# A change to a kernel

A Trainium2 kernel in Tile. Each change is traced through the code before it is run; then its result is given, and at the end why.

## The inputs

From the reference program:

~~~python
D_MODEL = 1024
BATCH = 1
SEQ = 2048
DEPTH = 1
CHUNK = 64
D_MIX = D_MODEL
D_MLSTM = D_MIX // 2
D_S5 = D_MIX - D_MLSTM
MLSTM_HEADS = 4
MLSTM_HEAD_DIM = D_MLSTM // MLSTM_HEADS
CONV_WIDTH = 4
S5_GROUP = 16
S5_GROUPS = D_S5 // S5_GROUP
S5_STATE = 64
PLE_DIM = 256
N_EXPERT_GROUPS = 4
EXPERTS_PER_GROUP = 8
N_EXPERTS = N_EXPERT_GROUPS * EXPERTS_PER_GROUP
TOP_K = 2
D_EXPERT = D_MODEL // 2
MOE_BLOCK = 128
D_IN = 3 * D_MLSTM + 2 * MLSTM_HEADS + D_S5
DEEPNORM_ALPHA = (2 * DEPTH) ** 0.25
DEEPNORM_BETA = (8 * DEPTH) ** -0.25
EPS = 1e-5
kernel_name = 'hybrid_mlstm_s5_hmoe_deepnorm'
_first_inputs = setup_inputs
_narrow_inputs = setup_inputs
~~~

The reference program's inputs, by name, type and shape:

~~~text
x: float32 [1, 2048, 1024]
p: float32 [1, 1, 2048, 256]
w_in: float32 [1, 1024, 2056]
conv_w: float32 [1, 4, 512]
conv_b: float32 [1, 512]
w_q: float32 [1, 4, 128, 128]
w_k: float32 [1, 4, 128, 128]
b_i: float32 [1, 4]
b_f: float32 [1, 4]
mh_g: float32 [1, 512]
lam_re: float32 [1, 32, 64]
lam_im: float32 [1, 32, 64]
log_dt: float32 [1, 32]
b_re: float32 [1, 32, 64, 16]
b_im: float32 [1, 32, 64, 16]
c_re: float32 [1, 32, 16, 64]
c_im: float32 [1, 32, 16, 64]
d_skip: float32 [1, 32, 16]
w_glu: float32 [1, 512, 512]
b_glu: float32 [1, 512]
s5_g: float32 [1, 512]
w_out: float32 [1, 1024, 1024]
ln1_g: float32 [1, 1024]
ln1_b: float32 [1, 1024]
w_grp: float32 [1, 1024, 4]
b_grp: float32 [1, 4]
w_rt: float32 [1, 1024, 32]
b_rt: float32 [1, 32]
w_eg: float32 [1, 32, 1024, 512]
w_eu: float32 [1, 32, 1024, 512]
w_ed: float32 [1, 32, 512, 1024]
ln2_g: float32 [1, 1024]
ln2_b: float32 [1, 1024]
w_pg: float32 [1, 1024, 1024]
b_pg: float32 [1, 1024]
w_pp: float32 [1, 256, 1024]
ple_g: float32 [1, 1024]
~~~

## The kernel

This version passes the check below. Parts that the changes do not touch are left out, as marked.

~~~python
from contextlib import ExitStack
import concourse.bass as bass
import concourse.tile as tile
from concourse import mybir
from concourse._compat import with_exitstack
F32 = mybir.dt.float32
F32R = mybir.dt.float32r
BF16 = mybir.dt.bfloat16
FP16 = mybir.dt.float16
I32 = mybir.dt.int32
AF = mybir.ActivationFunctionType
OP = mybir.AluOpType
AX = mybir.AxisListType
PSUM = bass.MemoryType.PSUM
DRAM = bass.MemoryType.DRAM
S = 2048
D = 1024
DM = 512
H = 4
DH = 128
NT = 16
E = 32
ALPHA = 2.0 ** 0.25
EPS = 1e-5
PI = 3.141592653589793
class K:
    pass
def psum(k, ctx, **bufs):
    k.pb = bufs
    k.psp = ctx.enter_context(k.tc.tile_pool(name="ps", bufs=1, reuse_waits="tile", space=PSUM))
def ptile(k, tag, shape):
    return k.psp.tile(shape, F32, name=tag, tag=tag, bufs=k.pb[tag])
def split(nc, k, hi, lo, src):
    return (nc.scalar.activation(hi, src, AF.Copy),
            nc.vector.tensor_tensor(lo, src, hi.bitcast(F32), OP.subtract))
def after(k, ctx, insts):
    for i in insts:
        ctx.enter_context(k.tc.issue_after(i.ins))
def mm3(nc, ps, l, r, start, stop):
    nc.tensor.matmul(ps, lhsT=l[0], rhs=r[0], start=start, stop=False)
    nc.tensor.matmul(ps, lhsT=l[0], rhs=r[1], start=False, stop=False)
    nc.tensor.matmul(ps, lhsT=l[1], rhs=r[0], start=False, stop=stop)
def bcast_row(ap, n, parts=128):
    return bass.AP(tensor=ap.tensor, offset=ap.offset, ap=[[0, parts], [1, n]])
# ... lines 45 to 50 stand in the diff
def weight_tile(k, shape, name):
    return k.sb.tile([128, 2] + shape, F32R, name=name, tag="W", bufs=NW)
def weight_units(k, src, kcs, n, per, raw, gain=None):
    nc = k.nc
    units = [weight_tile(k, [per, n], "wsp") for u in range(0, kcs, per)]
    m = max(1, 1024 // n)
    def emit():
        for c in range(0, kcs, m):
            r = raw([128, m, n])
            nc.sync.dma_start(r, src[:, c:c + m, :])
            for j in range(m):
                w = units[(c + j) // per]
# ... lines 63 to 65 left out
                else:
                    gc = gain[:, c + j:c + j + 1]
                    nc.scalar.activation(hi, r[:, j], AF.Copy, scale=gc)
                    nc.vector.scalar_tensor_tensor(lo, r[:, j], gc, hi.bitcast(F32), OP.mult, OP.subtract)
                yield
    def get(kc, a=0, b=n):
        w = units[kc // per]
        return w[:, 0, kc % per, a:b], w[:, 1, kc % per, a:b]
# ... lines 74 to 82 left out
def load_x(k, src, t):
    nc = k.nc
    raw = k.s5.tile([128, 8, 128], F32, name="xraw", tag="xrw", bufs=XR)
    nc.sync.dma_start(raw, src[t])
    xs = k.s5.tile([128, 2, 8, 128], F32R, name="xsp", tag="xs", bufs=2)
    split(nc, k, xs[:, 0], xs[:, 1], raw)
    return xs
def load_x3(k, ins, p, g, tag):
    nc = k.nc
    x = weight_tile(k, [8, 256], "x3")
    for a in range(2):
        raw = p.tile([128, 8, 128], F32, name=tag, tag=tag, bufs=XR if tag == "xrw" else 2)
        nc.sync.dma_start(raw, ins["xt"][2 * g + a])
        split(nc, k, x[:, 0, :, 128 * a:128 * a + 128], x[:, 1, :, 128 * a:128 * a + 128], raw)
    return x
def proj_tile(k, xs, getw, pieces):
    nc = k.nc
    out = []
    for a, b in pieces:
        ps = ptile(k, "mm", [128, 512])
        for kc in range(8):
            mm3(nc, ps[:, 0:b - a], (xs[:, 0, kc], xs[:, 1, kc]), getw(kc, a, b), kc == 0, kc == 7)
# ... lines 105 to 113 left out
def s5_prepare(k, ins):
    nc, sb = k.nc, k.s5
    v = nc.vector
    def small(name, n=16):
        return sb.tile([128, n], F32, name=name, bufs=1)
    prm = sb.tile([128, 3, 16], F32, name="s5prm", bufs=1)
    nc.scalar.dma_start(prm, ins["s5prm"])
    bre = sb.tile([128, 2, 16, 16], F32, name="s5b", bufs=1)
    nc.scalar.dma_start(bre, ins["s5b"])
    cre = k.s5c = sb.tile([128, 2, 16, 16], F32, name="s5c", bufs=1)
    nc.scalar.dma_start(cre, ins["s5c"])
    dcol = k.s5d = sb.tile([32, 16], F32, name="s5d", bufs=1)
    nc.scalar.dma_start(dcol, ins["s5d"])
    eye = k.s5eye = sb.tile([32, 16], F32, name="s5eye", bufs=1)
# ... lines 128 to 147 left out
    cs = sb.tile([128, 2, 16], F32, name="cs", bufs=1)
# ... lines 149 to 154 left out
    P = k.s5P = sb.tile([128, 2, 16, 17], F32, name="s5P", bufs=1)
    tmp = [sb.tile([128, 16, 8], F32, name=f"ptmp{i}", bufs=1) for i in range(4)]
# ... lines 157 to 167 left out
    for j in range(4):
        n = sb.tile([128, 2, 16], F32, name=f"cs{j}", bufs=1)
# ... lines 170 to 196 left out
    bb = k.s5bb = sb.tile([128, 2, 16, 16], F32, name="s5bb", bufs=1)
    t4 = [sb.tile([128, 16, 16], F32, name=f"btmp{i}", tag=f"s5tmp{i}", bufs=1) for i in range(4)]
    crb, cib = (a.unsqueeze(2).to_broadcast([128, 16, 16]) for a in (cr, ci))
    cmul(nc, v, bb[:, 0], bb[:, 1], crb, cib, bre[:, 0], bre[:, 1], t4)
    blk = k.s5blk = sb.tile([128, 2, 16, 32], F32, name="s5blk", bufs=1)
    v.memset(blk, 0.0)
    for g in range(2):
        pp = slice(64 * g, 64 * g + 64)
# ... lines 205 to 207 left out
    ph = k.s5ph = sb.tile([128, 2, 16, 128], F32, name="s5ph", bufs=1)
# ... lines 209 to 213 left out
    while n < 127:
        m = min(n, 127 - n)
        if n == 1:
            t = [sb.tile([128, 16, 64], F32, name=f"pht{i}", tag="T4", bufs=8) for i in range(4)]
# ... lines 218 to 223 left out
def s5_tables(k, q, T):
    nc, sb = k.nc, k.s5
    pr = slice(2 * q, 2 * q + 2)
    P, bb, cc = k.s5P, k.s5bb, k.s5c
    shp = [128, 2, 16, 16]
    wt = sb.tile([128, 2, 2, 256], F32, name="wt", tag="T4", bufs=8)
    tmp = [sb.tile([128, 2, 17, 16], F32, name=f"tmp{i}", tag=f"s5tmp{i}", bufs=1) for i in range(4)]
# ... lines 231 to 238 left out
    T.w = sb.tile([128, 2, 2, 2, 128], F32, name="w", tag="T4", bufs=8)
    for a in range(2):
        ps = ptile(k, "tr", [128, 2, 2, 128])
# ... lines 242 to 244 left out
        nc.scalar.activation(T.w[:, a], ps, AF.Copy)
        yield
    T.ca = sb.tile([128, 2, 2, 272], F32, name="ca", tag="T4", bufs=8)
# ... lines 248 to 250 left out
    gs = sb.tile([32, 2, 368], F32, name="gs", bufs=1)
    nc.vector.memset(gs[:, :, 0:112], 0.0)
    ps = ptile(k, "st", [128, 2, 256])
# ... lines 254 to 257 left out
    nc.scalar.activation(gs[:, :, 112:368], ps[0:32], AF.Copy)
# ... lines 259 to 264 left out
    T.tp = sb.tile([128, 2, 2, 256], F32, name="tp", tag="T4", bufs=8)
    base = k.gd[q]
    for kk in range(8):
        src = bass.AP(tensor=base.tensor, offset=base.offset + 16 * kk,
                      ap=[[368, 16], [16 * 368, 4], [1, 256]])
        nc.sync.dma_start(T.tp[16 * kk:16 * kk + 16].rearrange("p a g n -> p (a g) n"), src)
    yield
def s5_main(k, q, T):
    nc, sb = k.nc, k.s5
    v = nc.vector
    z = sb.tile([128, 16, 64], F32, name="z", tag="T4", bufs=8)
    nc.sync.dma_start(z, k.zd[:, :, 64 * q:64 * q + 64])
    yield
    zg = sb.tile([128, 4, 256], F32, name="zg", tag="T4", bufs=8)
    nc.scalar.activation(zg.rearrange("p g (t c) -> p g t c", c=16),
                         z.rearrange("p t (g c) -> p g t c", c=16), AF.Copy)
    yield
    u = sb.tile([128, 4, 2, 128], F32, name="u", tag="T4", bufs=8)
    for a in range(2):
        ps = ptile(k, "tr", [128, 2, 2, 128])
# ... lines 285 to 288 left out
        nc.scalar.activation(u[:, 2 * a:2 * a + 2], ps, AF.Copy)
        yield
    L = sb.tile([128, 2, 2, 128], F32, name="L", bufs=1)
    for a in range(2):
        ps = ptile(k, "st", [128, 2, 128])
# ... lines 294 to 301 left out
    t = [sb.tile([128, 2, 128], F32, name=f"t{i}", bufs=1) for i in range(4)]
    X = sb.tile([128, 2, 2, 128], F32, name="X", bufs=1)
# ... lines 304 to 310 left out
    Y = sb.tile([128, 2, 2, 128], F32, name="Y", bufs=1)
    for c in range(2):
        for a in range(2):
            v.tensor_tensor_scan(Y[:, c, a], k.s5r16[:, 2 * q + a:2 * q + a + 1].to_broadcast([128, 128]),
                                 X[:, c, a], 0.0, OP.mult, OP.add)
    yield
    S_ = sb.tile([128, 2, 2, 128], F32, name="S", bufs=1)
    v.memset(S_[:, :, :, 0:1], 0.0)
    n = 127
    v.tensor_tensor(t[0][:, :, 0:n], Y[:, 0, :, 0:n], ph[:, 0, :, 0:n], OP.mult)
    v.tensor_tensor(t[1][:, :, 0:n], Y[:, 1, :, 0:n], ph[:, 1, :, 0:n], OP.mult)
    v.tensor_tensor(t[2][:, :, 0:n], Y[:, 0, :, 0:n], ph[:, 1, :, 0:n], OP.mult)
    v.tensor_tensor(t[3][:, :, 0:n], Y[:, 1, :, 0:n], ph[:, 0, :, 0:n], OP.mult)
# ... lines 324 to 326 left out
    gy = sb.tile([128, 16, 64], F32, name="gy", tag="T4", bufs=8)
    ps = ptile(k, "yb", [128, 2, 2, 256])
# ... lines 329 to 364 left out
def phase1(k, ins):
    nc = k.nc
    with ExitStack() as ctx:
        psum(k, ctx, mm=2, tr=2, st=2, yb=1)
        k.s5 = ctx.enter_context(k.tc.tile_pool(name="s5", bufs=1, reuse_waits="tile"))
        def raw(s):
            return k.s5.tile(s, F32, name="wraw", tag="xrw", bufs=XR)
# ... lines 372 to 429 left out
def glu_stream(k, ins, p, raw):
# ... lines 431 to 436 left out
    def load(t):
        G[t] = p.tile([128, 512], F32, name="g", bufs=3)
        nc.sync.dma_start(G[t], k.gyd[128 * t:128 * t + 128])
    def tr(t):
        ps = ptile(k, "tr", [128, 4, 128])
        for c in range(4):
            nc.tensor.transpose(ps[:, c], G[t][:, 128 * c:128 * c + 128], k.ident)
        GT[t] = p.tile([128, 2, 4, 128], F32R, name="gt", bufs=2)
        split(nc, k, GT[t][:, 0], GT[t][:, 1], ps)
# ... lines 446 to 449 left out
    for t in range(NT):
# ... lines 451 to 455 left out
        ps = ptile(k, "mm", [128, 512])
# ... lines 457 to 461 left out
        nc.scalar.activation(zb, zb, AF.Tanh, scale=0.5)
        s2 = p.tile([128, 512], F32, name="s2", bufs=2)
        v.scalar_tensor_tensor(s2, zb, 1.0, G[t], OP.add, OP.mult)
        sq = p.tile([128, 2], F32, name="sq", bufs=2)
        nc.scalar.activation(zb, s2, AF.Square, accum_out=sq[:, 0:1])
        v.tensor_scalar(sq[:, 0:1], sq[:, 0:1], 1.0 / 512, 4 * EPS, OP.mult, OP.add)
        nc.gpsimd.tensor_tensor(sq[:, 1:2], sq[:, 0:1], k.mhalf[:, 0:1], OP.pow)
        yield
        nc.scalar.activation(s2, s2, AF.Copy, scale=sq[:, 1:2])
        nc.scalar.dma_start(k.ysd[128 * t:128 * t + 128], s2)
        yield
def gate_prep(k, ins, p):
# ... lines 474 to 480 left out
    ps = ptile(k, "tr", [128, 2, 128])
# ... lines 482 to 487 left out
    nc.scalar.activation(ea, ea, AF.Exp, scale=-1.0)
# ... lines 489 to 509 left out
    pr = ptile(k, "tr", [128, 2, 128])
# ... lines 511 to 522 left out
    pm = ptile(k, "tr", [128, 2, 128])
# ... lines 524 to 526 left out
    pm2 = ptile(k, "tr", [128, 2, 128])
# ... lines 528 to 532 left out
    nc.scalar.activation(bc, bc, AF.Exp, scale=-1.0)
    yield
    pt = ptile(k, "tr", [128, 2, 128])
# ... lines 536 to 540 left out
def mlstm_pass(k, ins):
    nc, v = k.nc, k.nc.vector
    with ExitStack() as ctx:
        psum(k, ctx, mm=4, tr=2, yb=1)
        gp = ctx.enter_context(k.tc.tile_pool(name="gl", bufs=1, reuse_waits="tile"))
        p = ctx.enter_context(k.tc.tile_pool(name="ml", bufs=1, reuse_waits="tile"))
# ... lines 547 to 554 left out
        for a, sc in ((0, 0.5), (1, 0.5 * DH ** -0.5)):
            r, sl = wqr[:, 4 * a:4 * a + 4], slice(4 * a, 4 * a + 4)
            nc.scalar.activation(wq[:, 0, sl], r, AF.Copy, scale=sc)
            v.scalar_tensor_tensor(wq[:, 1, sl], r, sc, wq[:, 0, sl].bitcast(F32), OP.mult, OP.subtract)
        X, UM, Q, KT = {}, {}, {}, {}
        k.mix = Mix(k, ins)
        def load(g):
            X[g] = load_x3(k, ins, p, g, "x3r")
# ... lines 563 to 569 left out
        def um(g):
            UM[g] = k.pre.tile([128, H, 259], F32, name="um", tag="xn", bufs=2)
# ... lines 572 to 576 left out
            for h in range(H):
                ps = ptile(k, "mm", [128, 512])
                for kc in range(8):
                    wh, wl = get_um(kc, 128 * h, 128 * h + 128)
                    mm3(nc, ps[:, 0:256], (wh, wl), (X[g][:, 0, kc], X[g][:, 1, kc]), kc == 0, kc == 7)
                nc.scalar.activation(UM[g][:, h, 3:259], ps[:, 0:256], AF.Copy)
# ... lines 583 to 588 left out
            nc.scalar.activation(c2, acc, AF.Tanh, scale=0.5)
# ... lines 590 to 593 left out
        def qk(g):
# ... lines 595 to 597 left out
            for h in range(H):
                ps = ptile(k, "mm", [128, 2, 256])
                for a in range(2):
                    mm3(nc, ps[:, a], (wq[:, 0, 4 * a + h], wq[:, 1, 4 * a + h]),
                        (cs[:, 0, h], cs[:, 1, h]), True, True)
                nc.scalar.activation(qk_[:, :, h], ps, AF.Copy)
                yield
        def chunk(j):
# ... lines 606 to 614 left out
            nc.sync.dma_start(MB, bass.AP(tensor=m.tensor, offset=m.offset, ap=[[0, 128], [128, 4], [1, 128]]))
# ... lines 616 to 620 left out
            for h in range(H):
                nc.scalar.activation(IB[:, h], MB[:, h], AF.Exp, scale=-1.0, bias=k.mprev[:, 4 * j + h:4 * j + h + 1])
            for h in range(H):
                nc.scalar.activation(Dm[:, h], Dm[:, h], AF.Exp, scale=-1.0, bias=k.gcol[:, 4 * j + h:4 * j + h + 1])
            psS = ptile(k, "tr", [128, H, 128])
            for h in range(H):
                nc.tensor.matmul(psS[:, h], lhsT=kT[:, h], rhs=qT[:, h], start=True, stop=True)
            psK = ptile(k, "tr", [128, H, 128])
# ... lines 629 to 636 left out
            for h in range(H):
                nc.scalar.activation(kn[:, h], psK[:, h], AF.Copy, scale=Dm[:, h, 127:128])
# ... lines 639 to 641 left out
            psA = ptile(k, "yb", [128, H, 256])
# ... lines 643 to 655 left out
            for a in (0, 2):
                psC = ptile(k, "mm", [128, 2, 256])
# ... lines 658 to 669 left out
            v.tensor_scalar(d4[:, 2], d4[:, 2], 4 * EPS, None, OP.add)
            nc.gpsimd.tensor_tensor(d4[:, 3], d4[:, 2], k.mhalf[:, 0:4], OP.pow)
# ... lines 672 to 675 left out
            for h in range(H):
                nc.scalar.activation(y[:, h], t1[:, h], AF.Identity, scale=d4[:, 4, h:h + 1], bias=d4[:, 5, h:h + 1])
            nc.scalar.dma_start(k.ymd[t0:t0 + 128], y.rearrange("p h d -> p (h d)"))
            yield
        def raw(s):
            return p.tile(s, F32, name="wraw", tag="x3r", bufs=2)
        load(1)
        glu = glu_stream(k, ins, gp, raw)
        gate = gate_prep(k, ins, p)
        step(gate, 2)
        for _ in um(0):
            step(gate)
        um1 = um(1)
        for _ in range(4):
            step(um1)
            step(gate)
        drain(gate)
# ... lines 693 to 705 left out
        for g in range(8):
            if g + 2 < 8:
                load(g + 2)
            qs = qk(g + 1) if g + 1 < 8 else none
            us = um(g + 2) if g + 2 < 8 else none
            if g == 6:
                k.get_out, ld = weight_units(k, ins["w_out"], 8, 1024, 2, raw, k.gain)
            for i in range(6):
# ... lines 714 to 733 left out
                if g == 7 and i in MTI:
                    k.mix.tr(MTI.index(i))
            if g == 6:
                k.mix.load(0)
                k.mix.load(1)
            drain(qs)
        drain(ld)
        drain(glu)
def bcast_tile(k, p, src, n, name):
# ... lines 743 to 749 stand in the diff
        v.bn_stats(st[:, i], r[:, 512 * i:512 * i + 512])
    m = p.tile([128, 5], F32, name="lnm", bufs=2)
    v.bn_aggr(m[:, 0:2], st)
    v.tensor_scalar(m[:, 2:3], m[:, 1:2], EPS, None, OP.add)
# ... lines 754 to 760 stand in the diff
    k.lg = p.tile([128, NT, 36], F32, name="lg")
    k.oh = p.tile([128, 2, NT, E], BF16, name="oh")
    c = p.tile([128, 876], F32, name="rconst")
    nc.sync.dma_start(c, ins["c_route"])
    at = 0
    for n, w in (("rc", 76), ("tokid", NT), ("b128", 16), ("keep", 512), ("iota", 128), ("tri", 128)):
        setattr(k, n, c[:, at:at + w])
        at += w
# ... lines 769 to 776 left out
class Mix:
    def __init__(self, k, ins):
        self.k, self.ins = k, ins
        self.M, self.MT, self.XN = {}, {}, {}
    def load(self, t):
        k, nc = self.k, self.k.nc
        m = self.M[t] = k.pre.tile([128, 1024], F32, name="mix", tag="mix", bufs=2)
        nc.sync.dma_start(m[:, 0:512], k.ymd[128 * t:128 * t + 128])
        nc.sync.dma_start(m[:, 512:1024], k.ysd[128 * t:128 * t + 128])
        self.XN[t] = k.pre.tile([128, 1024], F32, name="xn", tag="xn", bufs=2)
        nc.sync.dma_start(self.XN[t], self.ins["x"][128 * t:128 * t + 128])
    def tr(self, t):
        k = self.k
        mt = self.MT[t] = k.pre.tile([128, 2, 8, 128], F32R, name="mt", tag="mt", bufs=2)
        transpose8(k, self.M[t], mt)
def out_pass(k, ins):
    nc, v = k.nc, k.nc.vector
    with ExitStack() as ctx:
        psum(k, ctx, mm=4, tr=3, st=1)
        p = ctx.enter_context(k.tc.tile_pool(name="op", bufs=1, reuse_waits="tile"))
        get_w = k.get_out
        mix = k.mix
        MT, XN, X1 = mix.MT, mix.XN, {}
        R, XT, LT = {}, {}, {}
        def proj(t, a):
            if a == 0:
                R[t] = p.tile([128, 1024], F32, name="r", tag="r", bufs=2)
            sl = slice(512 * a, 512 * a + 512)
            ps = ptile(k, "mm", [128, 512])
            for kc in range(8):
                mm3(nc, ps, (MT[t][:, 0, kc], MT[t][:, 1, kc]), get_w(kc, 512 * a, 512 * a + 512), kc == 0, kc == 7)
            v.scalar_tensor_tensor(R[t][:, sl], XN[t][:, sl], ALPHA, ps, OP.mult, OP.add)
            if a == 1:
                X1[t] = p.tile([128, 1024], F32, name="x1", tag="x1", bufs=2)
                layer_norm(k, p, R[t], g1, b1, X1[t])
                nc.sync.dma_start(k.x1d[128 * t:128 * t + 128], X1[t])
        def xtr(t):
            XT[t] = p.tile([128, 8, 128], F32, name="x1T", tag="x1T", bufs=2)
            for a in range(2):
                ps = ptile(k, "tr", [128, 4, 128])
                for c in range(4):
                    nc.tensor.transpose(ps[:, c], X1[t][:, 512 * a + 128 * c:512 * a + 128 * c + 128], k.ident)
                nc.scalar.activation(XT[t][:, 4 * a:4 * a + 4], ps, AF.Copy)
        def logits(t):
            ps = ptile(k, "st", [128, 512])
            for kc in range(8):
                nc.tensor.matmul(ps[0:36, 0:128], lhsT=wr[:, kc], rhs=XT[t][:, kc], start=kc == 0, stop=kc == 7)
            LT[t] = p.tile([36, 128], F32, name="lgT", bufs=6)
            nc.scalar.activation(LT[t], ps[0:36, 0:128], AF.Identity, bias=br)
        def router(a):
            ps = ptile(k, "st", [128, 4, 128])
# ... lines 828 to 838 left out
        for t in range(NT):
            if t + 1 < NT and t + 1 >= len(MTI):
                mix.tr(t + 1)
# ... lines 842 to 847 left out
            if t + 2 < NT:
                mix.load(t + 2)
# ... lines 850 to 859 left out
        def raw(s):
            n[0] += 1
            return p.tile(s, F32, name="eraw", tag=("x1", "x1T")[n[0] % 2], bufs=2)
        dispatch(k, ins, ple, raw)
def route(k, p, a, b):
# ... lines 865 to 872 left out
    def first(vals, top, w, m, name):
# ... lines 874 to 890 left out
    og = first(e, me, w4, 4, "g")
# ... lines 892 to 900 left out
    o1 = first(ei, m1, w8, 8, "a")
    v.scalar_tensor_tensor(ei, o1, -3.0e38, ei, OP.mult, OP.add)
    red(m2, ei, OP.max)
    o2 = first(ei, m2, w8, 8, "b")
# ... lines 905 to 908 left out
    v.tensor_tensor(k.ew[:, 0, a:b], me, m1, OP.mult)
    v.tensor_tensor(k.ew[:, 1, a:b], k.ew[:, 0, a:b], m2, OP.mult)
# ... lines 911 to 918 left out
NB = NSTAT + NOVF
def dispatch(k, ins, ple, raw):
    nc, v = k.nc, k.nc.vector
    with ExitStack() as ctx:
        p = ctx.enter_context(k.tc.tile_pool(name="dp", bufs=1, reuse_waits="tile"))
# ... lines 924 to 928 left out
        psT = ptile(k, "tr", [128, 512])
        nc.tensor.matmul(psT, lhsT=k.onesb, rhs=flat, start=True, stop=True)
        psL = ptile(k, "tr", [128, 512])
# ... lines 932 to 940 left out
        pst = ptile(k, "st", [128, 512])
        nc.tensor.transpose(pst[0:E, 0:128], key, k.ident)
        kc = t("kc", E, 1)
        v.tensor_copy(kc, pst[0:E, 0:1])
        lt = t("lt", E, E, dt=BF16)
        v.tensor_scalar(lt, key[0:E], kc, None, OP.is_lt)
        gt = t("gt", E, E)
        v.tensor_scalar(gt, key[0:E], kc, None, OP.is_gt)
        pc = t("pc", E, 1)
        v.tensor_reduce(pc, gt, AX.X, OP.add)
        psp = ptile(k, "st", [128, 512])
# ... lines 952 to 954 left out
        pse = ptile(k, "st", [128, 512])
        nc.tensor.matmul(pse[0:1, 0:E], lhsT=k.ecol, rhs=ohp, start=True, stop=True)
        v.tensor_copy(k.eid[:, 0:E], pse[0:1, 0:E])
        k.moe = Experts(k, ins)
# ... lines 959 to 980 left out
        pso = ptile(k, "st", [128, 512])
# ... lines 982 to 988 left out
        psv = ptile(k, "st", [128, 512])
        nc.tensor.matmul(psv[0:1, 0:E], lhsT=k.ecol, rhs=m1, start=True, stop=True)
        v.tensor_copy(k.eid[:, E:2 * E], psv[0:1, 0:E])
        k.moe.early(2, raw, True)
# ... lines 993 to 1012 left out
        v.tensor_copy(k.dest, de)
        gi = t("gi", 128, 2, NT, dt=I32)
        v.tensor_scalar(gi, k.dest, 7, None, OP.logical_shift_right)
# ... lines 1016 to 1018 left out
        psi = ptile(k, "tr", [128, 512])
# ... lines 1020 to 1029 left out
        with ExitStack() as after_idx:
            after(k, after_idx, [k.idx_done])
            k.moe.early(2, raw, False)
EUNITS = [("g", 0), ("g", 1), ("u", 0), ("u", 1), ("d", 0), ("d", 1)]
RING, RAW = 7, 5
def expert_src(k, ins, reg, name, half):
    w = ins["w_e" + name][bass.ds(reg, 1)]
    if half < 2:
        m = 256 if name == "d" else 512
        w = w[:, m * half:m * half + m]
    return w.rearrange("o (k p) n -> p (o k) n", p=128)
def unit_shape(name):
    return [128, 2, 1024] if name == "d" else [128, 4, 512]
def unit_raw(k, name):
    return k.hp.tile(unit_shape(name), F32, name="eraw", tag="R", bufs=RAW)
def unit_tile(k, name, first):
    s = unit_shape(name)
    if first:
        return weight_tile(k, s[1:], "ew")
    return k.hp.tile([128, 2] + s[1:], F32R, name="ew", tag="H", bufs=RING - NW)
def whole_tile(k, name, first):
    s = [128, 4, 1024] if name == "d" else [128, 8, 512]
    if first:
        return k.sb.tile(s, F32, name="ew", tag="W", bufs=NW)
    return k.hp.tile(s, F32, name="ew", tag="H", bufs=RING - NW)
def unit_split(k, w, raw, pool=False):
    nc = k.nc
    h = nc.scalar.activation(w[:, 0], raw, AF.Copy)
    eng = nc.gpsimd if pool else nc.vector
    return h, eng.tensor_tensor(w[:, 1], raw, w[:, 0].bitcast(F32), OP.subtract)
def unit(k, name, src, first=True):
    raw = unit_raw(k, name)
    k.nc.sync.dma_start(raw, src)
# ... lines 1063 to 1070 stand in the diff
        k.nc.sync.dma_start(r, src[:, m * h:m * h + m])
        unit_split(k, w[:, :, m * h:m * h + m], r, pool)
    return w
def unit_get(units, name, kc, a, b):
    per = 2 if name == "d" else 4
    w = units[name, kc // per]
    return w[:, 0, kc % per, a:b], w[:, 1, kc % per, a:b]
def whole_get(units, name, kc, a, b):
    if (name, 2) in units:
        return units[name, 2][:, kc, a:b]
    per = 2 if name == "d" else 4
    return units["raw", name, kc // per][:, kc % per, a:b]
class Block:
    def __init__(self, k, idx, units, dst):
        self.k, self.idx, self.units, self.dst = k, idx, units, dst
        self.pair = len(units) == 2
    def gather(self, tag="xg"):
        k = self.k
        self.x = k.mp.tile([128, 1024], F32, name="xg", tag=tag, bufs=2)
        return k.nc.gpsimd.indirect_dma_start(out=self.x, out_offset=None, in_=k.x1d,
                                              in_offset=bass.IndirectOffsetOnAxis(ap=self.idx, axis=0))
    def tr(self):
        k = self.k
        if self.pair:
            self.xt = k.mp.tile([128, 8, 128], F32, name="xt", tag="xt", bufs=2)
        else:
            self.xt = k.mp.tile([128, 2, 8, 128], F32R, name="xt", tag="xt", bufs=2)
        return transpose8(k, self.x, self.xt, self.pair)
    def mm(self, ps, x, name, kc, a, start, stop):
        mm = self.k.nc.tensor.matmul
        if self.pair:
            for j, u in enumerate(self.units):
                sl = slice(64 * j, 64 * j + 64)
                mm(ps[sl], lhsT=x[:, kc, sl], rhs=whole_get(u, name, kc, a, a + 512), start=start, stop=stop)
        else:
            w = unit_get(self.units[0], name, kc, a, a + 512)
            for i, (l, r) in enumerate(((0, 0), (0, 1), (1, 0))):
                mm(ps, lhsT=x[:, l, kc], rhs=w[r], start=start and i == 0, stop=stop and i == 2)
    def up(self, name):
        k = self.k
        ps = ptile(k, "mm", [128, 512])
        for kc in range(8):
            self.mm(ps, self.xt, name, kc, 0, kc == 0, kc == 7)
            if kc == 3:
                yield
        if name == "g":
            self.h = k.mp.tile([128, 512], F32, name="h", bufs=4)
# ... lines 1118 to 1120 left out
    def ht(self):
        k = self.k
        ps = ptile(k, "tr", [128, 4, 128])
        for c in range(4):
            k.nc.tensor.transpose(ps[:, c], self.h[:, 128 * c:128 * c + 128], k.ident)
        if self.pair:
            self.hT = k.mp.tile([128, 4, 128], F32, name="hT", tag="hT", bufs=2)
            k.nc.scalar.activation(self.hT, ps, AF.Copy)
        else:
            self.hT = k.mp.tile([128, 2, 4, 128], F32R, name="hT", tag="hT", bufs=2)
            split(k.nc, k, self.hT[:, 0], self.hT[:, 1], ps)
    def down(self):
        k = self.k
        y = k.mp.tile([128, 1024], F32, name="y", tag="y", bufs=2)
        for a in range(2):
            ps = ptile(k, "yo", [128, 512])
            for kc in range(4):
                self.mm(ps, self.hT, "d", kc, 512 * a, kc == 0, kc == 3)
            k.nc.scalar.activation(y[:, 512 * a:512 * a + 512], ps, AF.Copy)
# ... lines 1140 to 1142 left out
def transpose8(k, x, xt, plain=False):
    for a in range(2):
        ps = ptile(k, "tr", [128, 4, 128])
        for c in range(4):
            k.nc.tensor.transpose(ps[:, c], x[:, 512 * a + 128 * c:512 * a + 128 * c + 128], k.ident)
        if plain:
            k.nc.scalar.activation(xt[:, 4 * a:4 * a + 4], ps, AF.Copy)
        else:
            last = split(k.nc, k, xt[:, 0, 4 * a:4 * a + 4], xt[:, 1, 4 * a:4 * a + 4], ps)
    return None if plain else last
def overflow(k, ins):
# ... lines 1154 to 1170 stand in the diff
            else:
                drain(b.up(name))
def ple_pass(k, ins, p):
    nc = k.nc
    w = early_unit(k, "d", ins["w_pp"], lambda s: k.pre.tile(s, F32, name="pr", tag="mix", bufs=2))
    P = {}
    def load(g):
        r = k.pre.tile([128, 4, 2, 128], F32, name="pr", tag="mix", bufs=2)
        nc.sync.dma_start(r, ins["pt"][4 * g:4 * g + 4].rearrange("t p k n -> p t k n"))
        P[g] = k.pre.tile([128, 2, 4, 2, 128], F32R, name="pt", tag="mt", bufs=2)
        split(nc, k, P[g][:, 0], P[g][:, 1], r)
    load(0)
    load(1)
    yield
    for t in range(NT):
        o = (p, k.pre)[t % 2].tile([128, 1024], F32, name="po", tag=("r", "xn")[t % 2], bufs=2)
        g, j = t // 4, t % 4
        for i in range(2):
            ps = ptile(k, "mm", [128, 512])
            sl = slice(512 * i, 512 * i + 512)
            for kc in range(2):
                mm3(nc, ps, (P[g][:, 0, j, kc], P[g][:, 1, j, kc]), (w[:, 0, kc, sl], w[:, 1, kc, sl]),
                    kc == 0, kc == 1)
            nc.scalar.activation(o[:, sl], ps, AF.Copy)
        nc.scalar.dma_start(k.pled[128 * t:128 * t + 128], o)
        if j == 3 and g + 2 < 4:
            load(g + 2)
# ... lines 1198 to 1226 left out
class Experts:
    def __init__(self, k, ins):
        self.k, self.ins = k, ins
        gs = interleave(groups())
        self.units = [{} for _ in range(E)]
        self.blocks, self.seq, self.items, self.halves, late = {}, [], [], {}, []
        for n, (es, bl, row) in enumerate(gs):
            for i, b in enumerate(bl):
                g = row + i
                self.blocks[n, i] = Block(k, k.idx[:, g:g + 1], [self.units[p] for p in b],
                                          k.yb[128 * g:128 * g + 128])
            ups, downs = group_items(n, bl)
            self.items += ups[:1] + late + ups[1:]
            late = downs
            if len(bl) > 1:
                self.items += downs
                late = []
            whole = [2] if len(bl) == 1 and len(es) == 2 else [0, 1]
            self.halves.update((p, whole) for p in es)
            self.seq += [(p, r, h) for r in "gud" for h in whole for p in es]
        self.items += late
        self.need = [[(p, r, h) for p in gs[n][1][b] for h in self.halves[p]] for r, n, b in self.items]
        self.raws, self.ready, self.regs = {}, set(), {}
        self.free, self.slot = [True] * NW + [False] * (RING - NW), {}
    def take(self, u):
        self.slot[u] = self.free.pop(0)
        return self.slot[u]
    def reg(self, p):
        if p not in self.regs:
            self.regs[p] = self.k.nc.sync.value_load(self.k.eid[0:1, p:p + 1], min_val=0, max_val=E - 1)
        return self.regs[p]
    def early(self, n, raw, pool):
        for _ in range(n):
            p, r, h = u = self.seq[len(self.ready)]
            self.raws[u] = None
            self.units[p][r, h] = early_unit(self.k, r, expert_src(self.k, self.ins, self.reg(p), r, h), raw, pool)
            self.ready.add(u)
            assert self.take(u)
    def issue(self, mark=False):
        nc = self.k.nc
        p, r, h = u = self.seq[len(self.raws)]
        if h == 2:
            self.raws[u] = None
            return
# ... lines 1271 to 1277 stand in the diff
            return
        p, r, h = u = self.seq[n]
        if u not in self.raws:
# ... lines 1281 to 1287 stand in the diff
        self.ready.add(u)
        while len(self.raws) < min(len(self.seq), n + 1 + RAW):
            self.issue()
    def run(self):
        k, items, need, blocks = self.k, self.items, self.need, self.blocks
        last = {u: i for i, us in enumerate(need) for u in us}
        xorder = [(n, b) for r, n, b in items if r == "g"]
        gathered = transposed = xlive = hlive = 0
        pend = []
        def xstep():
            nonlocal gathered, transposed, xlive
            while transposed < gathered and xlive < 2:
                blocks[xorder[transposed]].tr()
                transposed += 1
                xlive += 1
            while gathered < len(xorder) and gathered < transposed + 2:
                blocks[xorder[gathered]].gather()
                gathered += 1
        def hstep():
            nonlocal hlive
            if pend and hlive < 2:
                pend.pop(0).ht()
# ... lines 1310 to 1315 stand in the diff
                self.issue(True)
        x0 = blocks[xorder[0]].tr()
        transposed = xlive = 1
        ctx = ExitStack()
        after(k, ctx, x0)
        for i, (r, n, b) in enumerate(items):
            blk = blocks[n, b]
            if i:
                xstep()
            if i == 2:
                ctx.close()
# ... lines 1327 to 1335 left out
            drain(m)
            if r == "u":
                pend.append(blk)
                xlive -= 1
            elif r == "d":
                hlive -= 1
            for u in need[i]:
# ... lines 1343 to 1414 stand in the diff
    k.nc, k.tc = nc, tc
    with ExitStack() as ctx:
        k.const = ctx.enter_context(tc.tile_pool(name="const", bufs=1, reuse_waits="tile"))
        k.dr = ctx.enter_context(tc.tile_pool(name="dr", bufs=1, reuse_waits="tile", space=DRAM))
        k.ident = k.const.tile([128, 128], F32, name="ident")
        nc.scalar.dma_start(k.ident, ins["c_ident"])
        k.gain = k.const.tile([128, 8], F32, name="gain")
# ... lines 1422 to 1428 left out
        with ExitStack() as c1:
            k.sb = c1.enter_context(tc.tile_pool(name="sb", bufs=1, reuse_waits="tile"))
# ... lines 1431 to 1434 left out
            k.mhalf = k.const.tile([128, 16], F32, name="mhalf")
            nc.vector.memset(k.mhalf, -0.5)
            k.yb = k.dr.tile([NB * 128, D], F32, name="yb")
            zero = k.const.tile([128, 1, 128], F32, name="zero")
            nc.vector.memset(zero, 0.0)
            def fill():
                for g in range(NOVF):
                    r = k.yb[128 * (NSTAT + g):128 * (NSTAT + g) + 128]
# ... lines 1443 to 1446 left out
            cpre = ExitStack()
            k.pre = cpre.enter_context(tc.tile_pool(name="pre", bufs=1, reuse_waits="tile"))
            mlstm_pass(k, ins)
            k.pled = k.dr.tile([S, D], F32, name="pled")
            k.x1d = k.dr.tile([S, D], F32, name="x1d")
            cst = k.const
            k.ew = cst.tile([128, 2, NT], F32, name="ew")
            k.dest = cst.tile([128, 2, NT], I32, name="dest")
            k.idx = cst.tile([128, NB], I32, name="idx")
            k.eid = cst.tile([1, 2 * E], I32, name="eid")
            k.nov = cst.tile([1, 1], I32, name="nov")
            out_pass(k, ins)
            cpre.close()
            k.hp = c1.enter_context(tc.tile_pool(name="hp", bufs=1, reuse_waits="tile"))
            with ExitStack() as c3:
# ... lines 1462 to 1470 stand in the diff
    import numpy as np
    c = np.ascontiguousarray
    x = d["x"][0]
    w_in = d["w_in"][0]
    def kp(w):
        return c(w.reshape(-1, 128, w.shape[-1]).transpose(1, 0, 2))
    a = {}
    xt = x.T.reshape(8, 128, NT, 128)
    a["xt"] = c(xt.transpose(2, 1, 0, 3))
    a["xp"] = c(x.reshape(128, 16, 8, 128).transpose(1, 3, 2, 0))
# ... lines 1481 to 1484 left out
    def pl(m):
        return m.reshape(16, 128, *m.shape[2:]).swapaxes(0, 1)
    a["s5prm"] = c(np.stack([pl(d["lam_re"][0]), pl(d["lam_im"][0]),
                             pl(np.repeat(d["log_dt"][0][:, None], 64, 1))], 1))
    a["s5b"] = c(np.stack([pl(d["b_re"][0]), pl(d["b_im"][0])], 1))
    a["s5c"] = c(np.stack([pl(d[n][0].transpose(0, 2, 1)) for n in ("c_re", "c_im")], 1))
# ... lines 1491 to 1512 left out
    a["w_pg"], a["w_pp"] = kp(d["w_pg"][0]), kp(d["w_pp"][0])
# ... lines 1514 to 1516 left out
    a["fin"] = c(np.concatenate([d["ln2_g"], d["ln2_b"], d["b_pg"], d["ple_g"]], 1))
# ... lines 1518 to 1520 left out
_INS = ["x", "p", "w_in", "conv_w", "conv_b", "w_q", "w_k", "b_i", "b_f", "mh_g", "lam_re", "lam_im", "log_dt",
        "b_re", "b_im", "c_re", "c_im", "d_skip", "w_glu", "b_glu", "s5_g", "w_out", "ln1_g", "ln1_b",
        "w_grp", "b_grp", "w_rt", "b_rt", "w_eg", "w_eu", "w_ed", "ln2_g", "ln2_b", "w_pg", "b_pg", "w_pp", "ple_g"]
# ... lines 1524 to 1529 left out
    ins = {n[3:]: nc.dram_tensor(n, a.shape, mybir.dt.from_np(a.dtype), kind="ExternalInput").ap()
           for n, a in arrays.items()}
# ... lines 1532 to 1536 left out
~~~

## The check

Each version is built for the chip and then run in the instruction-level simulator with its race detector on. The run must end, and the outputs must be finite and agree with the reference within bounds. A version can fail by a data race, a semaphore race, a deadlock, NaN or inf, wrong values, a read of memory that it has not written, or a refusal by the build. The simulator fills memory that was never written with NaN and refuses most reads of bytes that still belong to an earlier tile. Tile gives a tile its slot at its first write; tiles of one tag take their slots in the order in which the code first writes them, while other ready work may be reordered; a deadlock over slots is found when the kernel is built.

## Change 1, to the kernel above

~~~diff
--- before.py
+++ after.py
@@ -45,6 +45,7 @@
 NW = 5
 XR = 3
 US = (3, 2, 0, 0, 0, 0)
+LEAD, FQ, FXN, FPL, FX2 = 2, 2, 2, 2, 3
 LDN, MTI = 2, (0,)
 QS = (0, 2, 2, 0, 0, 0)
 GLU0, GLUA, GLUB, S5N = 2, 10, 30, 7
@@ -743,7 +744,7 @@
     t = p.tile([128, n], F32, name=name)
     k.nc.scalar.dma_start(t, bcast_row(src, n))
     return t
-def layer_norm(k, p, r, g, b, out):
+def layer_norm(k, p, r, g, b, out, quick=False):
     nc, v = k.nc, k.nc.vector
     st = p.tile([128, 2, 6], F32, name="lnst", bufs=2)
     for i in range(2):
@@ -754,7 +755,7 @@
     nc.gpsimd.tensor_tensor(m[:, 3:4], m[:, 2:3], k.mhalf[:, 0:1], OP.pow)
     v.scalar_tensor_tensor(m[:, 4:5], m[:, 0:1], -1.0, m[:, 3:4], OP.mult, OP.mult)
     nc.scalar.activation(r, r, AF.Identity, scale=m[:, 3:4], bias=m[:, 4:5])
-    nc.gpsimd.tensor_tensor(r, r, g, OP.mult)
+    (v if quick else nc.gpsimd).tensor_tensor(r, r, g, OP.mult)
     v.tensor_tensor(out, r, b, OP.add)
 def route_consts(k, ins, p):
     nc = k.nc
@@ -1063,8 +1064,8 @@
     w = unit_tile(k, name, first)
     unit_split(k, w, raw)
     return w
-def early_unit(k, name, src, raw, pool=False):
-    w = unit_tile(k, name, True)
+def early_unit(k, name, src, raw, pool=False, first=True):
+    w = unit_tile(k, name, first)
     m = 1 if name == "d" else 2
     for h in range(2):
         r = raw([128, m] + unit_shape(name)[2:])
@@ -1154,17 +1155,19 @@
     nc = k.nc
     n = nc.values_load(k.nov[0:1, 0:1], min_val=0, max_val=NOVF)
     rows = k.yb.rearrange("(g p) n -> g p n", p=128)
+    def raw(s):
+        return k.mp.tile(s, F32, name="eraw", tag="y", bufs=2)
     with k.tc.For_i(0, n, 1) as i:
         reg = nc.sync.value_load(k.eid[0:1, bass.ds(i + E, 1)], min_val=0, max_val=E - 1)
         ic = k.mp.tile([128, 1], I32, name="ic")
         nc.vector.tensor_copy(ic, k.idx[:, bass.ds(i + NSTAT, 1)])
         units = {}
         b = Block(k, ic, [units], rows[bass.ds(i + NSTAT, 1)].rearrange("o p n -> p (o n)"))
-        b.gather("y")
+        b.gather("hT")
         b.tr()
         for name in "gud":
             for half in range(2):
-                units[name, half] = unit(k, name, expert_src(k, ins, reg, name, half), False)
+                units[name, half] = early_unit(k, name, expert_src(k, ins, reg, name, half), raw, first=False)
             if name == "d":
                 b.ht()
                 drain(b.down())
@@ -1271,7 +1274,7 @@
         raw = self.raws[u] = self.units[p]["raw", r, h] = unit_raw(self.k, r)
         if mark:
             nc.gpsimd.memset(raw[:, 0, 0:1], 0.0)
-        nc.sync.dma_start(raw, expert_src(self.k, self.ins, self.reg(p), r, h))
+        self.loaded = nc.sync.dma_start(raw, expert_src(self.k, self.ins, self.reg(p), r, h))
     def wstep(self):
         n = len(self.ready)
         if n == len(self.seq) or not self.free:
@@ -1281,7 +1284,7 @@
             self.issue()
         if h == 2:
             w = self.units[p][r, h] = whole_tile(self.k, r, self.take(u))
-            self.k.nc.sync.dma_start(w, expert_src(self.k, self.ins, self.reg(p), r, h))
+            self.loaded = self.k.nc.sync.dma_start(w, expert_src(self.k, self.ins, self.reg(p), r, h))
         else:
             w = self.units[p][r, h] = unit_tile(self.k, r, self.take(u))
             unit_split(self.k, w, self.raws[u], n % 4 == 3)
@@ -1310,6 +1313,7 @@
                 hlive += 1
         g = [blocks[xorder[j]].gather() for j in range(2)][1]
         gathered = 2
+        overflow(k, self.ins)
         with ExitStack() as ctx:
             after(k, ctx, [g])
             for _ in range(RAW):
@@ -1343,72 +1347,93 @@
                 if last[u] == i:
                     self.free.append(self.slot[u])
             self.wstep()
-def final_load(k, ins):
-    k.wpg = [unit(k, "d", ins["w_pg"][:, 2 * u:2 * u + 2]) for u in range(4)]
-    k.fin = k.sb.tile([128, 4, 1024], F32, name="c_fin", tag="W", bufs=NW)
-    k.nc.scalar.dma_start(k.fin.rearrange("p a n -> p (a n)"), bcast_row(ins["fin"], 4096))
-def final(k, ins, out):
-    nc, v = k.nc, k.nc.vector
-    with ExitStack() as ctx:
-        psum(k, ctx, mm=4, tr=4)
-        p = ctx.enter_context(k.tc.tile_pool(name="fin", bufs=1, reuse_waits="tile"))
-        W = k.wpg
-        g2, b2, bp, gp = (k.fin[:, i] for i in range(4))
-        Y, XN, PL, X2, XT = {}, {}, {}, {}, {}
-        def load(t):
-            yy = k.hp.tile([128, 2, 1024], F32, name="yy", tag="R", bufs=RAW)
-            Y[t] = [yy[:, 0], yy[:, 1]]
-            for i in range(2):
-                y = Y[t][i]
-                nc.gpsimd.indirect_dma_start(out=y, out_offset=None, in_=k.yb,
-                                             in_offset=bass.IndirectOffsetOnAxis(ap=k.dest[:, i, t:t + 1], axis=0))
-            XN[t] = p.tile([128, 1024], F32, name="xn", bufs=2)
-            nc.sync.dma_start(XN[t], k.x1d[128 * t:128 * t + 128])
-        def ln(t):
-            y0, y1 = Y[t]
-            nc.scalar.activation(y0, y0, AF.Copy, scale=k.ew[:, 0, t:t + 1])
-            v.scalar_tensor_tensor(y0, y1, k.ew[:, 1, t:t + 1], y0, OP.mult, OP.add)
-            v.scalar_tensor_tensor(y0, XN[t], ALPHA, y0, OP.mult, OP.add)
-            X2[t] = p.tile([128, 1024], F32, name="x2", tag="x2", bufs=3)
-            layer_norm(k, p, y0, g2, b2, X2[t])
-        def tr(t):
-            XT[t] = k.hp.tile([128, 2, 8, 128], F32R, name="xt2", tag="H", bufs=RING - NW)
-            transpose8(k, X2[t], XT[t])
-        def gate(t):
-            pl = p.tile([128, 1024], F32, name="pl", bufs=2)
-            nc.sync.dma_start(pl, k.pled[128 * t:128 * t + 128])
-            gt = p.tile([128, 1024], F32, name="gt", tag="gt", bufs=2)
-            sq = p.tile([128, 2], F32, name="sq", bufs=2)
-            nc.scalar.activation(gt, pl, AF.Square, accum_out=sq[:, 0:1])
-            v.tensor_scalar(sq[:, 0:1], sq[:, 0:1], 1.0 / 1024, EPS, OP.mult, OP.add)
-            nc.gpsimd.tensor_tensor(sq[:, 1:2], sq[:, 0:1], k.mhalf[:, 0:1], OP.pow)
-            nc.gpsimd.tensor_tensor(pl, pl, gp, OP.mult)
-            for a in range(2):
-                ps = ptile(k, "mm", [128, 512])
-                for kc in range(8):
-                    w = W[kc // 2]
+class Final:
+    def __init__(self, k, ins):
+        self.k, self.ins = k, ins
+        self.XN, self.PL = {}, {}
+        with ExitStack() as ctx:
+            after(k, ctx, [k.moe.loaded])
+            k.fin = k.sb.tile([128, 4, 1024], F32, name="c_fin", tag="W", bufs=NW)
+            k.nc.sync.dma_start(k.fin.rearrange("p a n -> p (a n)"), bcast_row(ins["fin"], 4096))
+            self.W = [unit(k, "d", ins["w_pg"][:, 2 * u:2 * u + 2]) for u in range(4)]
+            for t in range(2):
+                r = k.hp.tile([128, 2, 1024], F32, name="xp", tag="R", bufs=RAW)
+                self.rows(t, r[:, 0], r[:, 1])
+    def rows(self, t, xn, pl):
+        k, nc = self.k, self.k.nc
+        self.XN[t], self.PL[t] = xn, pl
+        nc.sync.dma_start(xn, k.x1d[128 * t:128 * t + 128])
+        nc.sync.dma_start(pl, k.pled[128 * t:128 * t + 128])
+    def run(self, out):
+        k, nc, v = self.k, self.k.nc, self.k.nc.vector
+        W = self.W
+        with ExitStack() as ctx:
+            psum(k, ctx, mm=4, tr=4)
+            p = ctx.enter_context(k.tc.tile_pool(name="fin", bufs=1, reuse_waits="tile"))
+            g2, b2, bp, gp = (k.fin[:, i] for i in range(4))
+            Y, X2, XT = {}, {}, {}
+            def load(t):
+                yy = k.hp.tile([128, 2, 1024], F32, name="yy", tag="R", bufs=RAW)
+                Y[t] = [yy[:, 0], yy[:, 1]]
+                for i in range(2):
+                    nc.gpsimd.indirect_dma_start(out=Y[t][i], out_offset=None, in_=k.yb,
+                                                 in_offset=bass.IndirectOffsetOnAxis(ap=k.dest[:, i, t:t + 1], axis=0))
+                if t > 1:
+                    self.rows(t, p.tile([128, 1024], F32, name="xn", bufs=FXN), p.tile([128, 1024], F32, name="pl", bufs=FPL))
+            def ln(t):
+                y0, y1 = Y[t]
+                if t < FQ:
+                    xn = self.XN[t]
+                    nc.scalar.activation(xn, xn, AF.Copy, scale=ALPHA)
+                    v.scalar_tensor_tensor(y0, y0, k.ew[:, 0, t:t + 1], xn, OP.mult, OP.add)
+                    v.scalar_tensor_tensor(y0, y1, k.ew[:, 1, t:t + 1], y0, OP.mult, OP.add)
+                else:
+                    nc.scalar.activation(y0, y0, AF.Copy, scale=k.ew[:, 0, t:t + 1])
+                    v.scalar_tensor_tensor(y0, y1, k.ew[:, 1, t:t + 1], y0, OP.mult, OP.add)
+                    v.scalar_tensor_tensor(y0, self.XN[t], ALPHA, y0, OP.mult, OP.add)
+                X2[t] = p.tile([128, 1024], F32, name="x2", tag="x2", bufs=FX2)
+                layer_norm(k, p, y0, g2, b2, X2[t], t < FQ)
+            def tr(t):
+                XT[t] = k.hp.tile([128, 2, 8, 128], F32R, name="xt2", tag="H", bufs=RING - NW)
+                transpose8(k, X2[t], XT[t])
+            def gate(t):
+                pl = self.PL[t]
+                gt = p.tile([128, 1024], F32, name="gt", tag="gt", bufs=2)
+                sq = p.tile([128, 2], F32, name="sq", bufs=2)
+                nc.scalar.activation(gt, pl, AF.Square, accum_out=sq[:, 0:1])
+                v.tensor_scalar(sq[:, 0:1], sq[:, 0:1], 1.0 / 1024, EPS, OP.mult, OP.add)
+                nc.gpsimd.tensor_tensor(sq[:, 1:2], sq[:, 0:1], k.mhalf[:, 0:1], OP.pow)
+                nc.gpsimd.tensor_tensor(pl, pl, gp, OP.mult)
+                def close(sl):
+                    nc.scalar.activation(gt[:, sl], gt[:, sl], AF.Sigmoid)
+                    v.scalar_tensor_tensor(gt[:, sl], pl[:, sl], sq[:, 1:2], gt[:, sl], OP.mult, OP.mult)
+                    v.tensor_tensor(gt[:, sl], gt[:, sl], X2[t][:, sl], OP.add)
+                    nc.sync.dma_start(out[128 * t:128 * t + 128, sl], gt[:, sl])
+                for a in range(2):
+                    ps = ptile(k, "mm", [128, 512])
                     sl = slice(512 * a, 512 * a + 512)
-                    mm3(nc, ps, (XT[t][:, 0, kc], XT[t][:, 1, kc]), (w[:, 0, kc % 2, sl], w[:, 1, kc % 2, sl]),
-                        kc == 0, kc == 7)
-                v.tensor_tensor(gt[:, sl], ps, bp[:, sl], OP.add)
-            nc.scalar.activation(gt, gt, AF.Sigmoid)
-            v.scalar_tensor_tensor(gt, pl, sq[:, 1:2], gt, OP.mult, OP.mult)
-            v.tensor_tensor(gt, gt, X2[t], OP.add)
-            nc.sync.dma_start(out[128 * t:128 * t + 128], gt)
-        load(0)
-        load(1)
-        load(2)
-        ln(0)
-        ln(1)
-        tr(0)
-        for t in range(NT):
-            if t + 3 < NT:
-                load(t + 3)
-            if t + 1 < NT:
-                tr(t + 1)
-            if t + 2 < NT:
-                ln(t + 2)
-            gate(t)
+                    for kc in range(8):
+                        w = W[kc // 2]
+                        mm3(nc, ps, (XT[t][:, 0, kc], XT[t][:, 1, kc]), (w[:, 0, kc % 2, sl], w[:, 1, kc % 2, sl]),
+                            kc == 0, kc == 7)
+                    v.tensor_tensor(gt[:, sl], ps, bp[:, sl], OP.add)
+                    if t == NT - 1:
+                        close(sl)
+                if t < NT - 1:
+                    close(slice(0, 1024))
+            for t in range(LEAD + 1):
+                load(t)
+            for t in range(LEAD):
+                ln(t)
+            tr(0)
+            for t in range(NT):
+                if t + LEAD + 1 < NT:
+                    load(t + LEAD + 1)
+                if t + 1 < NT:
+                    tr(t + 1)
+                if t + LEAD < NT:
+                    ln(t + LEAD)
+                gate(t)
 def build(tc, ins, outs, dbg=()):
     nc = tc.nc
     k = K()
@@ -1462,9 +1487,8 @@
                 k.mp = c3.enter_context(tc.tile_pool(name="mp", bufs=1, reuse_waits="tile"))
                 psum(k, c3, mm=3, tr=3, yo=2)
                 k.moe.run()
-                final_load(k, ins)
-                overflow(k, ins)
-            final(k, ins, outs["out"])
+                fin = Final(k, ins)
+            fin.run(outs["out"])
         for name in dbg:
             nc.sync.dma_start(outs["d_" + name], getattr(k, name))
 def layout(d):
~~~

### Trace

1. Hunks in order.
- New constants: `LEAD, FQ, FXN, FPL, FX2 = 2, 2, 2, 2, 3`.
- `layer_norm` gains `quick`; the multiply by `g` goes to VectorE or GpSimd, SBUF operands.
- `early_unit` gains `first`; `first=False` gives tag "H" in `k.hp`, `RING - NW` = 2 slots.
- `overflow`: raw tiles on tag "y" of `k.mp` (2 slots), gather on tag "hT" (2 slots), `early_unit` replaces `unit`.
- `issue`, `wstep`: `self.loaded` keeps the last expert weight DMA.
- `run`: `overflow` is called after the two first gathers (tag "xg").
- `Final.__init__`: `k.fin` and four `W` units on tag "W" (`NW` = 5), raws and two "xp" tiles on tag "R" (`RAW` = 5). `Final.run`: "yy" on "R", "xn" and "pl" with 2 slots each, "x2" with 3, split `close` on the last tile.
- `build`: `Final(k, ins)` inside `c3`, `fin.run` after it.

2. Moved `overflow`, inputs. It reads `k.nov`, `k.eid[0:1, i + E]`, `k.idx[:, i + NSTAT]` and `k.x1d`. `k.eid[:, E:2 * E]` is written in `dispatch`, `k.x1d` in `out_pass`; both precede `k.moe.run()`. The writers of `k.nov` and `k.idx` are left out. The loop writes rows `i + NSTAT` of `k.yb`, read only by the gathers of `load`.

3. Moved `overflow`, slots at entry. Live are the two "xg" tiles and four early units on "W". The loop uses "hT", "xt", "y", "H", "h", "ic" and PSUM tags, never "xg" or "W". `self.issue(True)` comes after the loop, so "R" is untouched. Nothing held outside is needed inside.

4. Slots inside one trip. Tag "hT": the gathered `self.x` [128, 1024] takes one slot and is freed by the transposes of `b.tr()`; `self.hT` [128, 2, 4, 128] takes the other; both are 4096 bytes. Tag "H": g0, g1 are freed by `up("g")`, then u0, u1, then d0, d1. Tag "y": each raw is [128, 2, 512] or [128, 1, 1024], 4096 bytes, freed by its `unit_split`; twelve raws precede `y` in `down`. The writes `w[:, :, m*h:m*h+m]` cover all 4 (or 2) chunks. The loop closes without a cycle.

5. `Final.__init__`. Tag "W": `k.fin` plus four units fill five slots; earlier holders are freed by expert matmuls. Tag "R": four raws freed by `unit_split`, then xp0 and xp1. `after` adds an ordering edge to `k.moe.loaded`, traced earlier, so the edge points backward in program order. xp0 and xp1 stay live until `gate(0)` and `gate(1)`, since `pl` is `r[:, 1]`.

6. Tag "R" in `run`. Prologue: yy0, yy1, yy2 beside xp0, xp1 make five. `ln(0)` and `ln(1)` free yy0 and yy1, their last reader being `v.tensor_tensor(out, r, b, OP.add)`. yy3 (t=0) and yy4 (t=1) find a freed slot; yy5 (t=2) follows `ln(2)`, `ln(3)` and `gate(0)`. Five slots are enough.

7. Tag "xn", 2 slots. xn2 in the prologue, xn3 at t=0, xn4 at t=1 takes xn2's slot, freed by `ln(2)` at t=0. In general xn(t+3) needs `ln(t+1)`, traced one trip earlier. Closed by `ln(t + LEAD)`.

8. Tag "pl", 2 slots. The old code loaded `pl` inside `gate(t)`; now `rows` loads it in `load`, three tiles ahead. pl2 in the prologue, pl3 at t=0, pl4 at t=1. pl4 needs pl2's slot, freed by `close` in `gate(2)`, traced at t=2, later than the DMA. Does this form a cycle? A tile gets its slot at first write and other ready work may be reordered, so the question is whether `gate(2)` depends on anything behind the pl4 write.

9. Dependencies of `gate(2)`: pl2 (loaded), XT[2] from `tr(2)`, X2[2] from `ln(2)`, a "gt" slot freed by the store of `gate(0)`, "sq", `W`, `k.fin`, `k.mhalf`, PSUM "mm". `tr(2)` needs an "H" slot, freed by the matmuls of `gate(0)`. The stores of `gate(0)`, `gate(1)` share the sync queue with pl4 but carry no tag or data tie to it; they are ready work. The tag order binds only pl5, pl6 behind pl4. In general pl(t+3) waits for `gate(t+1)`, which reads pl(t+1), XT[t+1], X2[t+1], none downstream of pl(t+3). Last trips: pl15 at t=12 waits for `gate(13)`, then `gate(15)` reads it. The chain is acyclic; the load is merely delayed.

10. Tags "x2" and "H". X2[t+2] at trip t needs the slot of X2[t-1], freed by `gate(t-1)`; `FX2` = 3 equals the old count. XT[t+1] needs XT[t-1]'s slot, freed likewise. The loop with `LEAD` = 2 issues `load(t+3)`, `tr(t+1)`, `ln(t+2)`, `gate(t)`.

11. Values in `ln` for t < 2. xn becomes ALPHA·xn in place, read only in `ln`; y0 = y0·ew0 + xn; y0 = y1·ew1 + y0. The sum matches the other branch up to rounding order. The operands are fp32 SBUF tiles starting at partition 0, with a [128, 1] scalar, legal for VectorE; the Trainium skill, "VectorE: DVE Perf Modes", ties its two-input hang to inputs starting in different quadrants, which is not the case here. The quick multiply `r * g` has the same shape.

12. `close`. For t < 15, one call over 0:1024 after both halves of `gt` are written. For t = 15, `close(0:512)` follows the a=0 add, `close(512:1024)` the a=1 add. The `Square` writes all of `gt` first and `pl * gp` precedes both calls. Both column halves of `out` rows 1920 to 2047 are stored once, as 2 KiB runs.

13. DRAM order. xp loads read `k.x1d` and `k.pled`, written before the experts. The gathers of `k.yb` are traced after all block stores and after the loop. The zero `fill` call site is left out.

14. Space. "hT" and "y" keep 4096 bytes per slot. Pool "fin" holds 2+2+3+2 tiles of 4 KiB as before; "xp" is 8 KiB like "yy". No growth. PSUM is mm=4, tr=4, eight banks.

15. Weighing. No race, stale read or wrong value was found. The riskiest new access is the `pl` load in `self.rows(...)` with `bufs=FPL` = 2, whose slot is freed by a later-traced `gate(t+1)`; it is closed by `v.scalar_tensor_tensor(gt[:, sl], pl[:, sl], ...)` in that gate, which depends on nothing behind the load. A deadlock at build from this wait is the main alternative. The forecast is a pass.

Verdict before the run: it passes the check (chance of passing: 66 in 100).

### Result

The version passed the check.

## Why change 1 passed

A near version deadlocked:

~~~text
DeadlockException: Deadlock detected!
Tile eraw_15104 (needed by I-15062, BassTileLoopBlock from kernel.py::1158) is waiting for a slot of tag 'R' of pool 'hp' (bufs=5); only 2 of that tag's slots are held (by xp_15042, xp_15045), but this control-flow block can't start until as many are free as its body uses.
If the tiles on a line above must be live at the same time, raise bufs= for their tag or give some of them another tag.
  line 1555, in kernel: with tile.TileContext(nc) as tc:
~~~

From that version to this one:

~~~diff
--- before.py
+++ after.py
@@ -1065,6 +1065,6 @@
     unit_split(k, w, raw)
     return w
-def early_unit(k, name, src, raw, pool=False):
-    w = unit_tile(k, name, True)
+def early_unit(k, name, src, raw, pool=False, first=True):
+    w = unit_tile(k, name, first)
     m = 1 if name == "d" else 2
     for h in range(2):
@@ -1156,4 +1156,6 @@
     n = nc.values_load(k.nov[0:1, 0:1], min_val=0, max_val=NOVF)
     rows = k.yb.rearrange("(g p) n -> g p n", p=128)
+    def raw(s):
+        return k.mp.tile(s, F32, name="eraw", tag="y", bufs=2)
     with k.tc.For_i(0, n, 1) as i:
         reg = nc.sync.value_load(k.eid[0:1, bass.ds(i + E, 1)], min_val=0, max_val=E - 1)
@@ -1162,9 +1164,9 @@
         units = {}
         b = Block(k, ic, [units], rows[bass.ds(i + NSTAT, 1)].rearrange("o p n -> p (o n)"))
-        b.gather("y")
+        b.gather("hT")
         b.tr()
         for name in "gud":
             for half in range(2):
-                units[name, half] = unit(k, name, expert_src(k, ins, reg, name, half), False)
+                units[name, half] = early_unit(k, name, expert_src(k, ins, reg, name, half), raw, first=False)
             if name == "d":
                 b.ht()
@@ -1312,4 +1314,5 @@
         g = [blocks[xorder[j]].gather() for j in range(2)][1]
         gathered = 2
+        overflow(k, self.ins)
         with ExitStack() as ctx:
             after(k, ctx, [g])
@@ -1486,5 +1489,4 @@
                 k.moe.run()
                 fin = Final(k, ins)
-                overflow(k, ins)
             fin.run(outs["out"])
         for name in dbg:
~~~

The fragile place is the `For_i` block in `overflow`. The deciding rule comes from the message: a control-flow block "can't start until as many are free as its body uses".

In the near version the loop followed `Final(k, ins)` and built six units through `unit`, each with an `eraw` tile on tag 'R' (`RAW` = 5). `xp_15042` and `xp_15045` held two slots, leaving three, fewer than the body needs (likely all five). Those tiles carry `pl` and are released in `gate(0)` and `gate(1)` of `fin.run`, which need the `X2` that `ln` makes from the gathers of `k.yb`, and these wait for the block's stores to `k.yb`, so `eraw_15104` never gets a slot. In the original kernel the same loop followed `final_load`, whose 'R' tiles were raws that `unit_split` frees at once.

Two edits keep this version clear. `overflow(k, self.ins)` now sits in `run` after the first two gathers, before `self.issue(True)` and before any "xp" tile. Its raws come from `k.mp.tile(s, F32, name="eraw", tag="y", bufs=2)` and its gather from `b.gather("hT")`, so the body uses no 'R' slot. At entry the printed code holds only "xg" and "W" tiles in `k.sb`, `k.hp` and `k.mp`, and the body's "hT", "xt", "y", "H" and "h" slots are free. Either edit alone: not run. Chip: not run.

The trace in hindsight. Step 3 decided it: the loop's tags are disjoint from the tiles held at entry, though the rule for a block's start was not stated and step 15 ranked the `pl` load as riskier.

Step 9 is false in "binds only pl5, pl6 behind pl4": tag order binds pl5 to pl15, eleven tiles; the finding of no cycle stands.

The result settles, for the build and simulator, that the `pl` wait on the later-traced `gate(t+1)` forms no cycle. Step 2 rested on left-out writers of `k.nov` and `k.idx`, step 3's count of four early units on the printed `early` calls, step 13 on the left-out calls of `fill` and `ple_pass`.

To carry over. When a change moves a `For_i` block or adds prefetched tiles that live across it, list every tag the body uses and count the slots free at entry; a tile on one of those tags that is released only by code after the block can stop it from starting.
